# A change to a kernel

A Trainium2 kernel in raw Bass. Each change is traced through the code before it is run; then its result is given, and at the end why.

## The inputs

From the reference program:

~~~python
D_MODEL = 2048
BATCH = 1
SEQ = 256
DEPTH = 1
HEAD_DIM = 128
N_HEADS_A = 8
N_HEADS_B = 8
D_A = N_HEADS_A * HEAD_DIM
D_B = N_HEADS_B * HEAD_DIM
D_MIX = D_A + D_B
IDX_HEADS = 16
IDX_DIM = 64
DSA_TOPK_MAX = 256
MOBA_BLOCK = 256
MOBA_TOPK_MAX = 3
DSA_Q_CHUNK = 64
MOBA_Q_CHUNK = 16
RMS_EPS = 1e-6
NEG_INF = -1e30
COL_WIDTHS = [D_A, D_A, D_A, D_A,
              IDX_HEADS * IDX_DIM, IDX_DIM, IDX_HEADS,
              D_B, D_B, D_B, D_B]
D_IN = sum(COL_WIDTHS)
COL_SPLITS = [int(s) for s in np.cumsum(COL_WIDTHS)[:-1]]
D_MIX_2 = D_MODEL
RWKV_HEAD = 64
RWKV_WIDTH = D_MIX_2 // 2
RWKV_HEADS = RWKV_WIDTH // RWKV_HEAD
DECAY_LORA = 64
AAA_LORA = 64
GATE_LORA = 160
GN_EPS = 64e-5
QK_NOPE = 128
QK_ROPE = 64
V_HEAD = 128
MLA_WIDTH = D_MIX_2 - RWKV_WIDTH
MLA_HEADS = MLA_WIDTH // V_HEAD
Q_LORA = 512
KV_LORA = 512
ROPE_THETA = 10000.0
Q_BLOCK = 128
D_FF = 5632
CONV_W = 3
NORM_EPS = 1e-6
NEG_INF_2 = -1e30
D_IN_2 = sum(IN_SPLITS)
def setup_inputs(seed=0):
    out = dict(first_inputs(seed))
    for name, value in second_inputs(seed + 1).items():
        if name != "x":
            out[name + "_2"] = value
    return out
def setup_inputs(seed=0):
    import zlib
    import numpy as np
    out = dict(_drawn_inputs(seed))
    spreads = {}
    factors = {'b_ada': 5.589,
     'g_norm': 4.218,
     'q_norm_a': 8.0,
     'k_norm_a': 8.0,
     'k_norm_idx': 5.782,
     'q_norm_b': 8.0,
     'k_norm_b': 8.0,
     'rwkv_w2_2': 64.0,
     'rwkv_k_k_2': 27.481,
     'rwkv_gn_w_2': 16.184,
     'rwkv_gn_b_2': 45.61,
     'mla_q_norm_g_2': 8.0,
     'mla_kv_norm_g_2': 5.574,
     'ffn_conv_b_2': 27.61,
     'rwkv_k_a_2': 5.085,
     'rwkv_r_k_2': 3.729,
     'ffn_norm_g_2': 7.636}
    for name, (base, spread) in spreads.items():
        noise = np.random.default_rng([zlib.crc32(name.encode()), seed]).standard_normal(out[name].shape)
        drawn = base * np.exp(spread * noise) if base else spread * noise
        out[name] = jnp.asarray(drawn.astype(out[name].dtype))
    for name, factor in factors.items():
        out[name] = (out[name] * factor).astype(out[name].dtype)
    return out
~~~

## The kernel

This version passes the check below. Parts that the changes do not touch are left out, as marked.

~~~python
from contextlib import ExitStack
import numpy as np
import concourse.bass as bass
from concourse import mybir
F32 = mybir.dt.float32
F32R = mybir.dt.float32r
I32 = mybir.dt.int32
ALU = mybir.AluOpType
ACT = mybir.ActivationFunctionType
AX_X = mybir.AxisListType.X
ds = bass.ds
P = 128
L = 256
TT = L // P
D = 2048
KT = D // P
# ... lines 17 to 20 left out
IDX_COL = 4 * D_A
KW_COL = IDX_COL + IDX_HEADS * IDX_DIM
# ... lines 23 to 27 left out
NSLOT = 4
PK = 4
PIECES = KT // PK
CH = 512
# ... lines 32 to 92 left out
def build(nc, a, out):
    ctx = ExitStack()
    with ctx:
# ... lines 96 to 99 left out
        BANK = [ctx.enter_context(nc.psum_tensor(f"bank{i}", [P, 512], F32)) for i in range(8)]
# ... lines 101 to 105 left out
        WR = sb("WR", 4096, NSLOT, PK * CH)
        WL = sb("WL", 4096, NSLOT, PK * CH, dt=F32R)
        WH = sb("WH", 12288, 2, PK * CH, dt=F32R)
        HX = sb("HX", 16384, 2, KT, L, dt=F32R)
        HH, HL = HX[:, 0], HX[:, 1]
# ... lines 111 to 123 left out
        used = [0]
        def at(off, *shape):
# ... lines 126 to 128 left out
            used[0] = off + n
# ... lines 130 to 176 left out
        CA = at(4608, KT, 32)
        ada_w = [at(8192 + PK * CH * i, PK * CH) for i in range(4)]
        gate_sum = at(19200, CH)
        xT = at(0, KT, L)
        c_rows = at(16896, P)
        gate_row = at(22016, D)
        CW = at(24224, KT, 32)
# ... lines 184 to 215 left out
        HX2 = sb("HX2", 27088 + 13744, 2, KT, L, dt=F32R)
# ... lines 217 to 260 left out
        AH = sb("AH", 16384, 2, PK, L, dt=F32R)
        AL = sb("AL", 18432, 2, PK, L, dt=F32R)
# ... lines 263 to 265 left out
        HX3 = sb("HX3", 27088 + 11312, 2, KT, L, dt=F32R)
# ... lines 267 to 272 left out
        piece_done = sem("piece_done")
        lo_ready_dve = sem("lo_ready_dve")
        half_done = sem("half_done")
# ... lines 276 to 300 left out
        hi_ready, lo_ready, ht_ready, a_ready, c_wide = map(
            sem, ["hi_ready", "lo_ready", "ht_ready", "a_ready", "c_wide"])
# ... lines 303 to 428 left out
        n_wo = n_gate + KT
# ... lines 430 to 454 left out
        def tiles_of(n):
            return PK
        def nth(n):
            return n - sum(whole(m) for m in range(n))
        n_end = n_dn + 4 * (FT // PK)
# ... lines 460 to 465 left out
        def lows_before(n):
            split = [m for m in range(n) if not whole(m)]
            both = sum(shared(m) for m in split)
            return 2 * len(split) - both, both
        def low_part(eng, n, s, more, ready):
            w = (s, width_of(n), tiles_of(n))
            eng.wait_ge(hi_ready, more * 2 + (2 * nth(n) + s + 1))
            eng.tensor_tensor(half(WL, n % NSLOT, *w), half(WR, n % NSLOT, *w), half(WH, nth(n) % 2, *w),
# ... lines 474 to 490 left out
        def view(tensor, at_slot, width, k=PK):
            return tensor[:, at_slot, :].rearrange("p (k n) -> p k n", k=k)[:, :, 0:width]
        def half(tensor, at_slot, s, width, k):
            return view(tensor, at_slot, width, k)[:, s * k // 2:(s + 1) * k // 2, :]
        @block.sync
        def _(sp):
            def load(n, src, width, k=PK, shift=0):
                if n >= NSLOT or not isinstance(shift, int):
                    sp.wait_ge(piece_done, shift + (n - NSLOT + 1))
                sp.dma_start(view(WR, n % NSLOT, width, k), src).then_inc(piece_in[n % NSLOT], 16)
            def chunk(n, w, c0, width, shift=0):
                for q in range(PIECES):
                    src = w[q * PK * P:(q + 1) * PK * P, ds(c0, width)]
                    load(n + q, src.rearrange("(k p) n -> p k n", p=P), width, shift=shift)
            w_ada, w_in, w_out = a["w_ada"][0], a["w_in"][0], a["w_out"][0]
            def ada_row(n, k, c0):
                if n >= NSLOT:
                    sp.wait_ge(piece_done, n - NSLOT + 1)
                sp.dma_start(WR[:, n % NSLOT, :], w_ada[k * P:(k + 1) * P, c0:c0 + D]).then_inc(piece_in[n % NSLOT], 16)
            w_mod = w_ada[:, 0:2 * D].rearrange("(i k p) (h c n) -> i c p k h n", k=2, p=P, h=2, c=4)
            def ada_quarter(m, first, end):
                for i in range(first, end):
# ... lines 513 to 518 left out
            def in_piece(q, i):
                c0, width = ((KW_COL, P), (0, CH), (IDX_COL, CH), (CH, CH), (IDX_COL + CH, CH))[i]
                src = w_in[q * PK * P:(q + 1) * PK * P, c0:c0 + width]
                load(n_in + IN_PIECES * q + i, src.rearrange("(k p) n -> p k n", p=P), width)
# ... lines 523 to 531 left out
            for q in range(4):
                in_piece(q, 0)
                in_piece(q, 1)
                for i, (first, end) in enumerate(((0, 3), (3, 4), (4, 6))):
                    if q < 3:
                        ada_quarter(q + 1, first, end)
# ... lines 538 to 544 left out
            for k in range(KT):
# ... lines 546 to 554 left out
            def low_rank(n, name, p0, r0, r):
                sp.wait_ge(piece_done, n - NSLOT + 1)
# ... lines 557 to 559 left out
            for n, w, width in ((n_uq, w_uq, 2 * (DH + ROPE)), (n_ukv, w_ukv, 4 * DH)):
                for j in range(4):
                    load(n + j, w[:, j * width:(j + 1) * width].rearrange("(k p) n -> p k n", p=P), width)
            low_rank(n_g2, "rwkv_g2_2", 0, 0, P)
            low_rank(n_g2 + 1, "rwkv_g2_2", 0, P, 32)
            for m, (c, q) in enumerate(WO2_ORDER):
# ... lines 566 to 569 left out
                src = a["w_out_2"][0][q * PK * P:(q + 1) * PK * P, c * CH:(c + 1) * CH]
# ... lines 571 to 575 left out
            with sp.Fori(0, FT // PK) as i:
                for c in range(4):
                    src = wd[ds(i * (PK * P), PK * P), c * CH:(c + 1) * CH]
                    load(n_dn + c, src.rearrange("(k p) n -> p k n", p=P), CH, shift=i * PIECES)
            for s in range(2):
                for t in range(TT):
                    sp.wait_ge(fin_ready, TT * s + t + 1)
                    o = slice(s * D // 2, (s + 1) * D // 2)
# ... lines 584 to 586 left out
        def _(pool):
# ... lines 588 to 609 left out
            def lows(first, end):
                with pool.Fori(0, (end - first) // PIECES) as i:
                    for q in range(PIECES):
                        low(first + q, i * PIECES)
# ... lines 614 to 632 left out
            pool.wait_ge(piece_done, n_low)
# ... lines 634 to 649 left out
            pool.wait_ge(rk_ready, 1)
            pool.wait_ge(piece_done, n_g2)
            pool.wait_ge(kk_ready, 1)
            def fold(dst, src):
                own.link(pool.tensor_tensor(dst, src[:, 0:N], src[:, N:2 * N], ALU.add))
            def half_blocks(dst, compare):
                own.link(pool.affine_select(out=block_tmp, in_=head_ones, compare_op=compare, fill=0.0, base=0,
                                            pattern=[[1, P]], channel_multiplier=-1))
                fold(dst, block_tmp)
            half_blocks(below, ALU.is_gt)
            half_blocks(upto_diag, ALU.is_ge)
            def level_mask(dst, b, odd):
                own.link(pool.memset(block_tmp, 0.0))
                v = block_tmp.rearrange("p (j two m) -> p j two m", two=2, m=b)[:, :, odd, :]
                nb, at_row = P // (2 * b), (1 - odd) * b
                own.link(pool.memset(v, 1.0))
                own.link(pool.affine_select(out=v, in_=v, compare_op=ALU.is_ge, fill=0.0, base=-at_row,
                                            pattern=[[-2 * b, nb], [0, b]], channel_multiplier=1))
                own.link(pool.affine_select(out=v, in_=v, compare_op=ALU.is_ge, fill=0.0, base=at_row + b - 1,
                                            pattern=[[2 * b, nb], [0, b]], channel_multiplier=-1))
                fold(dst, block_tmp)
            level_mask(level0, 1, 0)
            for m in range(LEVELS):
                level_mask(level[m], 1 << m, 1)
            pool.memset(small[:, 508:509], 0.0).then_inc(scan_masks, 1)
            P_, S_ = Steps(pe_step, pe_names), Steps(pe_state, pe_state_names)
            D_, L_ = Steps(dve_step, dve_names), Steps(pool_step, pool_names)
            def below_level(m, s, c):
                if c >= 1:
                    P_.wait(pool, f"T{m}_{s}", c - 1)
                L_.mark(pool.tensor_tensor(LM[s][m - 1], LBr[c % 2][s][:, :, 1, :],
                                           level[m].unsqueeze(1).to_broadcast([P, 4, N]), ALU.mult), f"M{m}_{s}")
            for c in range(NCH):
                for s in range(2):
                    D_.wait(pool, f"LB_{s}", c)
                    below_level(1, s, c)
                    if c >= 2:
                        S_.wait(pool, f"U_{s}", c - 2)
                    z = Zi[c % 2][s]
                    L_.mark(pool.tensor_tensor(z, LBr[c % 2][s][:, :, 1, :], level[0].unsqueeze(1).to_broadcast([P, 4, N]),
                                               ALU.mult), f"Zm_{s}")
                    L_.wait(pool, f"Zm_{s}", c)
                    L_.mark(pool.tensor_tensor(z, z, I2.unsqueeze(1).to_broadcast([P, 4, N]), ALU.add), f"Z0_{s}")
                    for m in range(2, LEVELS):
                        below_level(m, s, c)
            own.link(pool.memset(head_sel, 0.0))
            for g in range(4):
                v = head_sel.rearrange("p (h m) -> p h m", h=2)
                own.link(pool.affine_select(out=v, in_=v, compare_op=ALU.not_equal, fill=1.0, base=-32 * g,
                                            pattern=[[-16, 2], [0, N]], channel_multiplier=1))
            pool.memset(small[:, 509:510], 0.0).then_inc(sel_set, 1)
            for g in range(4):
                k = slice(8 + 2 * g, 10 + 2 * g)
                pool.wait_ge(y_hi, g + 1)
                pool.tensor_tensor(HL[:, k, :], YMT[:, 2 * g:2 * g + 2, :], HH[:, k, :], ALU.subtract).then_inc(ht_ready, 1)
                if g == 1:
                    low(n_wo2)
            for m in range(1, PIECES):
                low(n_wo2 + m)
            lows(n_wo2 + PIECES, n_dn)
            lows(n_dn, n_end)
# ... lines 711 to 716 stand in the diff
                    pe.wait_ge(lo_ready_dve, more + (by_dve + 1))
                elif k % (pk // 2) == 0:
                    pe.wait_ge(lo_ready, more * (1 if shared(n) else 2) + (by_pool + k // (pk // 2) + 1))
            def done(k, last, pk=PK):
                if k == pk // 2 - 1:
                    last.then_inc(half_done, 1)
                elif k == pk - 1:
                    last.then_inc(piece_done, 1)
            def arrived(n):
                pe.wait_ge(piece_in[n % NSLOT], 16 * (n // NSLOT + 1))
            def product(out, stat, mov, start, stop):
# ... lines 728 to 745 stand in the diff
                    for k in range(pk):
                        kk = q * pk + k
                        begin(kk)
                        split(n + q, k, more, pk)
                        for f in range(width // P):
                            o = slice(f * P, (f + 1) * P)
                            last = product(BANK[2 * pair + f // 2][:, (f % 2) * L:(f % 2 + 1) * L],
                                           (wh[:, k, o], wl[:, k, o]), (HH[:, kk, :], HL[:, kk, :]),
                                           kk == 0 and f % 2 == 0, kk == KT - 1)
                        done(k, last, pk)
# ... lines 756 to 775 stand in the diff
                    o = slice(32 * g, 32 * g + 32)
                    last = pe.matmul(bank[o, :], CW[:, k, :], WR[:, n % NSLOT, g * CH:(g + 1) * CH], start=k == 0,
                                     stop=k == KT - 1)
                last.then_inc(piece_done, 1)
            def mod_piece(n):
                i = n % 8
                pe.wait_ge(ada_in[n % 4], 32 * (n // 4 + 1))
                if i == 0 and n >= 8:
                    pe.wait_ge(mod_ready, n // 8)
                for g in range(4):
                    o = slice(32 * g, 32 * g + 32)
                    last = pe.matmul(BANK[0][o, :], CA[:, 2 * i + g // 2, :], ada_w[n % 4][:, g * CH:(g + 1) * CH],
                                     start=i == 0, stop=i == 7)
                last.then_inc(ada_done, 1)
            def mod_cols(m):
                pe.wait_ge(row_took, m + 1)
                for j in range(4):
                    last = pe.matmul(BANK[0][:, 2 * j:2 * j + 2], mod_row[:, j * P:(j + 1) * P], half_col,
                                     start=True, stop=True)
                last.then_inc(mod_cols_ready, 1)
            def piece(n, q, token, first, width):
                if token:
                    i = (n - n_in) % IN_PIECES
                    if q == 3 and i == 3:
                        pe.wait_ge(act_took, 4)
                    elif q or i == 3:
                        pe.wait_ge(qsum_took, 4 * q + (2 if i == 3 else 0))
                wh, wl = view(WH, nth(n) % 2, width), view(WL, n % NSLOT, width)
                for k in range(PK):
                    kk = q * PK + k
                    if kk % 2 == 0:
                        pe.wait_ge(ht_ready, kk // 2 + 1)
                    split(n, k)
                    if token:
                        for t in range(TT):
                            o = slice(t * P, (t + 1) * P)
                            last = product(BANK[first + t][:, 0:width], (HH[:, kk, o], HL[:, kk, o]),
                                           (wh[:, k, :], wl[:, k, :]), k == 0, k == PK - 1)
                    else:
                        for f in range(width // P):
                            o = slice(f * P, (f + 1) * P)
                            last = product(BANK[first + f // 2][:, (f % 2) * L:(f % 2 + 1) * L],
                                           (wh[:, k, o], wl[:, k, o]), (HH[:, kk, :], HL[:, kk, :]),
                                           kk == 0 and f % 2 == 0, kk == KT - 1)
                    done(k, last)
            def to_feature(src, g, first, base, scaled=False):
                bank = BANK[first + (base + g) % 2]
                if base + g >= 2:
                    pe.wait_ge(xT_taken, 2 * (base + g - 1))
                for f in range(2):
                    for t in range(TT):
                        o = bank[:, f * L + t * P:f * L + (t + 1) * P]
                        x = src[:, t, (2 * g + f) * P:(2 * g + f + 1) * P]
                        last = (pe.matmul(o, x, diag[:, t, :], start=True, stop=True) if scaled else
                                pe.transpose(o, x, ident[:]))
                last.then_inc(xT_ready, 1)
            def all_to_feature(src, kt, first, base):
                for g in range(kt // 2):
                    to_feature(src, g, first, base)
            def taken(ht, *turn):
                def begin(kk):
                    if kk % 2 == 0:
                        if turn and kk // 2 + 2 < 8:
                            turn[0](kk // 2 + 2)
                        pe.wait_ge(ht_ready, ht + kk // 2 + 1)
                return begin
            pe.wait_ge(consts_set, 1)
            pe.wait_ge(c_in, 16)
            pe.transpose(BANK[7][:, 0:KT], c_rows[0:KT, :], ident[0:KT, 0:KT]).then_inc(cT_ready, 1)
# ... lines 845 to 865 left out
            for q in range(4):
                more = 8 * (q + 1)
                mod_cols(q)
                for i, (token, first, width) in enumerate(((False, 1, P), (True, 2, CH), (False, 4, CH), (True, 2, CH), (False, 6, CH))):
# ... lines 870 to 872 left out
                    piece(n_in + IN_PIECES * q + i, q, token, first, width)
# ... lines 874 to 893 left out
            def index_from(s):
                def begin(kk):
                    if kk % 2 == 1:
                        index_step(s + kk // 2)
                return begin
# ... lines 899 to 907 left out
            def first_heads(c):
                def begin(kk):
                    if kk == (6, 10)[c]:
                        if c == 0:
                            pe.wait_ge(kb_ready, 1)
                        turn_heads(0, c)
                return begin
            for b in range(2):
                for j in range(8):
# ... lines 917 to 919 left out
                    begin = lambda kk: None
                    if b == 0 and j in (2, 3):
                        begin = first_heads(j - 2)
                    elif b == 0 and j in (5, 6):
                        begin = index_from(8 * (j - 5))
                    tok_chunk(n_br + PIECES * j, j % 2, CH, more=b * (8 * PIECES), begin=begin)
# ... lines 926 to 952 left out
            def gate_chunk(g):
                o = slice(32 * g, 32 * g + 1)
# ... lines 955 to 974 left out
            def beside_out(c):
                if c == 0:
                    return y_turned
                def begin(kk):
                    if kk in (6, 10):
                        turn_x(2 * (c - 1) + (kk == 10), 16, 0)
                return begin
            for c in range(4):
                if c >= 2:
                    pe.wait_ge(x_updated, 2 * (c - 1))
                tok_chunk(n_wo + PIECES * c, c % 2, CH, begin=beside_out(c))
# ... lines 986 to 988 left out
            def last_turns(base, updated, ht):
                def begin(kk):
                    if kk in (4, 6):
                        turn_x(6 + (kk == 6), base, updated)
                    if kk % 2 == 0:
                        pe.wait_ge(ht_ready, ht + kk // 2 + 1)
                return begin
            pe.wait_ge(x_updated, 6)
            wide_chunk(n_wag, 6, 3 * P, begin=last_turns(16, 0, 16), hx=HX2)
            row_of(1, 1)
            pe.wait_ge(xT_taken, 2 * 24)
            for j in range(3):
                if j == 2:
                    pe.wait_ge(act_took, ACT_RKV + 2)
                tok_chunk(n_c + PIECES * j, (2, 1, 2)[j], C_WIDTH[j], hx=HX2)
            def rkv_chunk(i, j):
# ... lines 1005 to 1012 left out
                wide_chunk(n_rkv + PIECES * j, 4 * j, CH, more=i * (2 * PIECES), hx=HX2)
# ... lines 1014 to 1029 left out
            for g in range(4):
                if g == 2:
                    pe.wait_ge(xT_taken, 2 * 29)
                for f in range(2):
                    for q in range(2):
                        rows_ = slice(64 * q, 64 * q + 64)
# ... lines 1036 to 1040 left out
                else:
                    last.then_inc(piece_done, 2)
            pe.wait_ge(rw_small_took, 4)
            for part, (n, stride) in enumerate(((n_uq, 192), (n_uq + 2, 192), (n_ukv, 256), (n_ukv + 2, 256))):
# ... lines 1045 to 1065 left out
                width = stride - P
                for m in range(2):
                    for t in range(TT):
                        for k in range(4):
                            last = pe.matmul(BANK[2 + t][:, 2 * m * width:2 * (m + 1) * width].rearrange("p (h n) -> p h n", h=2),
# ... lines 1071 to 1073 left out
                    last.then_inc(piece_done, 1)
# ... lines 1075 to 1086 left out
            def gate_rank(g):
# ... lines 1088 to 1103 left out
                else:
                    last.then_inc(piece_done, 2)
# ... lines 1106 to 1122 left out
            halves = (slice(0, N), slice(N, P))
            chunk_of = lambda v, c: v[:, :, c * C:(c + 1) * C]
            def four(s, bank, c0, width, *terms):
                o = BANK[4 * s + bank][:, c0:c0 + 4 * width].rearrange("p (q n) -> p q n", q=4)
# ... lines 1127 to 1170 left out
                    elif m == 2:
                        AS_.wait(pe, f"P1_{s}", c)
                        D_.wait(pe, f"Z{LEVELS - 1}_{s}", c)
                        S_.mark(four(s, 2, 4 * N, N, (of_pair(Zi[par][s]), of_pair(P1[s]))), f"U_{s}")
                    elif m == 3:
                        AS_.wait(pe, f"U_{s}", c)
                        S_.mark(four(s, 2, 0, N, *([(of_pair(ST[s]), of_set(r_, s))] if c else []), (of_pair(Us[s]), lb(s, 0)),
                                     (of_pair(Vp[par][s]), ak(s, 0))), f"Y_{s}")
                if m == 3 and c < NCH - 1:
                    for s in range(2):
                        tok = lambda i: (lambda h, q: BKt[par][s][h, (4 * i + q) * N:(4 * i + q + 1) * N])
                        S_.mark(four(s, 3, 0, N, (tok(0), of_pair(Us[s])), (tok(1), of_pair(Vp[par][s]))), f"S_{s}")
            pe.wait_ge(ops_ready, 5)
            pe.wait_ge(scan_masks, 1)
            for c in range(NCH):
                par = c % 2
                products(c)
                for m in range(1, LEVELS):
                    for s in range(2):
                        L_.wait(pe, f"M{m}_{s}", c)
                        if m == 1:
                            D_.wait(pe, f"X0_{s}", c)
                        else:
                            A_.wait(pe, f"X{m - 1}_{s}", c)
                        if m == 4 and c >= 1:
                            DS_.wait(pe, f"Sum_{s}", c - 1)
                        P_.mark(four(s, 3, 0, N, (of_pair(LM[s][m - 1]), of_pair(Xi[s]))), f"T{m}_{s}")
                    if c >= 1 and m < 3:
                        state_step(m, c - 1)
                    for s in range(2):
                        D_.wait(pe, f"T{m}_{s}", c)
                        if m == 1:
                            L_.wait(pe, f"Z0_{s}", c)
                            D_.wait(pe, f"AK_{s}", c)
                        if m < LEVELS - 1:
                            P_.mark(four(s, 0, 0, N, (of_pair(Zi[par][s]), of_pair(T2[s]))), f"X{m}_{s}")
                        P_.mark(four(s, 1, 0, N, (of_pair(T2[s]), of_pair(Zi[par][s]))), f"Z{m}_{s}")
                    if c >= 1 and m == 3:
                        state_step(m, c - 1)
                    if c == NCH - 1 and m == 4:
                        state_step(1, c)
            for m in (2, 3):
                state_step(m, NCH - 1)
            for s in range(2):
                AS_.wait(pe, f"Y_{s}", NCH - 1)
            pe.wait_ge(g_copied, 4)
            for g in range(4):
                pe.matmul(BANK[g][:, :], head_ones, YR[:, 2 * g:2 * g + 2, :], start=True, stop=True) \
                    .then_inc(y_sum, 1)
            def y_squares():
                for g in range(4):
                    pe.wait_ge(y_sq, g + 1)
                    last = pe.matmul(BANK[0][32 * g:32 * g + 32, :], head_rows, YQ[:, 2 * g:2 * g + 2, :], start=True, stop=True)
                last.then_inc(y_sum, 1)
            def y_spread():
                pe.wait_ge(y_rstd_sq, 1)
                pe.wait_ge(sel_set, 1)
                for g in range(4):
                    o = slice(32 * g, 32 * g + 32)
                    pe.matmul(BANK[g][:, :], head_sel[o, :], y_scale[o, :], start=True, stop=True).then_inc(y_sum, 1)
            def out2_piece(m, begin=lambda kk: None):
# ... lines 1232 to 1246 stand in the diff
            def recurred(kk):
                if kk % 2 == 0:
                    pe.wait_ge(g_took, kk + 2)
            out2_piece(0, attended)
            y_squares()
            out2_piece(1, attended)
            y_spread()
            for m in range(2, 4):
                out2_piece(m)
            pe.wait_ge(y_normed, 2)
            for m in range(4, 6):
                out2_piece(m)
            for m in range(6, 8):
                out2_piece(m, recurred)
            for m in range(8, 4 * PIECES):
                if m == 12:
                    pe.wait_ge(x_updated, 8 + 4)
                if m in (9, 10, 11, 12, 13, 14):
                    turn_x(m - 9, 35, 8)
                out2_piece(m)
            def turns3(kk):
                last_turns(35, 8, 28)(kk)
                if kk == 12:
                    row_of(7, 2)
            def gate_up(i, begin=lambda kk: None):
                pe.wait_ge(raw_taken, i * 4 + RAW_C)
                wide_chunk(n_gu, 0, CH, more=i * (2 * PIECES), begin=begin, hx=HX3)
                if isinstance(i, int):
                    pe.wait_ge(row_ready_taken, 2)
                pe.wait_ge(up_taken, i * 4 + 1)
                wide_chunk(n_gu + PIECES, 4, CH, more=i * (2 * PIECES), hx=HX3)
            gate_up(0, begin=turns3)
            with pe.Fori(1, FF // CH) as i:
                gate_up(i)
            def down(g, first, final, more=0):
                pe.wait_ge(a_ready, more + (g + 1))
                for c in range(4):
                    if first and c % 2 == 0:
# ... lines 1285 to 1297 stand in the diff
                down(2, False, False, more=i * 2)
            down(9, False, False)
            down(10, False, True)
        @block.scalar
        def _(act):
            own = Chain(act, act_chain_s)
            act.dma_start(c_rows[0:KT, :], a["c"][0].rearrange("(a n) -> a n", n=P)).then_inc(c_in, 16)
            for t in range(TT):
                act.dma_start(X[:, t, :], a["x"][0, t * P:(t + 1) * P, :]).then_inc(x_in, 16)
            def high(n, more=0, first=lambda s: None):
                for s in range(2):
                    first(s)
                    if s == 0:
                        act.wait_ge(piece_in[n % NSLOT], more * (16 // NSLOT) + 16 * (n // NSLOT + 1))
                    if nth(n) >= 2 or not isinstance(more, int):
                        if s == 0:
                            act.wait_ge(half_done, more + (nth(n) - 1))
                        else:
                            act.wait_ge(piece_done, more + (SPLIT[nth(n) - 2] + 1))
                    w = (s, width_of(n + more if isinstance(more, int) else n), tiles_of(n))
                    act.activation(half(WH, nth(n) % 2, *w), half(WR, n % NSLOT, *w), ACT.Copy).then_inc(hi_ready, 1)
            def rest_then_next(n, more=0, following=True, rest=True):
                for q in (2, 3, 4, 5)[0 if rest else 2:4 if following else 2]:
                    high(n + q, more)
            def sqrt_of(dst, src):
                return act.activation(dst, src, ACT.Sqrt)
            def read_chunk(n, pair, dsts, func=ACT.Copy, more=0, width=CH, parts=P):
                act.wait_ge(piece_done, more + (n + PIECES))
                for t, dst in enumerate(dsts):
                    act.activation(dst, BANK[2 * pair + t][0:parts, 0:width], func).then_inc(act_took, 1)
            act.wait_ge(cT_ready, 1)
            act.activation(cs, BANK[7][:, 0:KT], ACT.Silu).then_inc(cs_ready, 1)
            act.wait_ge(rows_clear, 1)
            load_params(act, PARAMS[:18])
            act.wait_ge(x_in, 32)
            for t in range(TT):
                act.activation(XN[t], X[:, t, :], ACT.Square, accum_out=ss[:, t:t + 1]).then_inc(ssq_ready, 1)
            act.wait_ge(var_ready, 1)
            sqrt_of(rstd, rstd).then_inc(rstd_ready, 1)
            act.wait_ge(rstd_ready, 1)
            act.activation(XN[1], X[:, 1, :], ACT.Copy, scale=rstd[:, 1:2]).then_inc(xn_ready, 1)
            for g in range(8):
                act.wait_ge(xT_ready, g + 1)
                act.activation(xT[:, 2 * g:2 * g + 2, :].rearrange("p f n -> p (f n)"), BANK[4 + g % 2][:, :],
                               ACT.Copy).then_inc(xT_taken, 2)
            def take_feature(dsts, base, gains=None, first=4):
                for g in range(len(dsts) // 2):
                    act.wait_ge(xT_ready, base + g + 1)
                    for f in range(2):
                        k = 2 * g + f
                        act.activation(dsts[k], BANK[first + (base + g) % 2][:, f * L:(f + 1) * L], ACT.Copy,
                                       scale=gains[k] if gains else 1.0).then_inc(xT_taken, 1)
            def take_one(hf, g, base, ht, gains):
                act.wait_ge(xT_ready, base + g + 1)
                if g >= 2:
                    act.wait_ge(ht_ready, ht + g - 1)
                for f in range(2):
                    act.activation(hf[:, g % 2, f, :], BANK[4 + (base + g) % 2][:, f * L:(f + 1) * L], ACT.Copy,
                                   scale=gains[2 * g + f]).then_inc(xT_taken, 1)
            def take_split(hf, groups, base, ht, n, gains=None, biases=None):
                for g in range(groups):
# ... lines 1359 to 1372 left out
            for q in range(4):
# ... lines 1374 to 1382 left out
                if q == 3:
                    act.wait_ge(piece_done, n + 1)
# ... lines 1385 to 1389 left out
            def take_stage(i):
                act.wait_ge(piece_done, n_in + 3 * IN_PIECES + 2 * i + 2)
                for t in range(TT):
                    act.activation(stage[:, i, t, :], BANK[2 + t][:, :], ACT.Copy).then_inc(act_took, 1)
            def take_queries(j):
                act.wait_ge(piece_done, n_in + 3 * IN_PIECES + 2 * j + 3)
# ... lines 1396 to 1432 left out
            for b in range(2):
                more = b * (8 * PIECES)
                for j in range(8):
                    if b == 0 and j < 2:
                        continue
                    n, pair = n_br + PIECES * j, j % 2
                    scoring = b == 0 and j in (5, 6)
                    relus = lambda p: dict(first=lambda s: index_relu(8 * (j - 5) + 2 * p + s)) if scoring else {}
# ... lines 1441 to 1449 left out
                    if j < 4:
                        if j >= 2:
                            act.wait_ge(headT_ready, b * 4 + (j - 1))
                        read_chunk(n, pair, [stage[:, j % 2, t, :] for t in range(TT)], more=more)
                    elif j < 6:
                        read_chunk(n, pair, [V1[:, ds(b, 1), t, (j - 4) * CH:(j - 3) * CH].rearrange("p o n -> p (o n)")
                                             for t in range(TT)], more=more)
                    else:
                        read_chunk(n, pair, [Z1[:, ds(b, 1), t, (j - 6) * CH:(j - 5) * CH].rearrange("p o n -> p (o n)")
# ... lines 1459 to 1461 left out
            act.wait_ge(piece_done, n_gate)
            act.dma_start(gate_row, a["b_ada"][0:1, 2 * D:3 * D].to_broadcast([P, D])).then_inc(bgate_in, 16)
            def take_y(g):
                act.wait_ge(xT_ready, 8 + g + 1)
                act.activation(HH[:, 2 * g:2 * g + 2, :].rearrange("p k n -> p (k n)"), y_bank(g)[:, :],
                               ACT.Copy).then_inc(xT_taken, 2)
            def gate_then_high(h):
                if h in Y_TURNS:
                    take_y(Y_TURNS.index(h))
                if h == 2 * HEADS - 1:
                    act.wait_ge(piece_done, n_gate + KT)
# ... lines 1473 to 1490 left out
            gains2 = [col("attn_norm_g_2", k) for k in range(KT)]
# ... lines 1492 to 1512 left out
            for j in range(3):
                rest_then_next(n_c + PIECES * j)
                act.wait_ge(piece_done, n_c + PIECES * (j + 1))
# ... lines 1516 to 1535 left out
            def low_rank_out(r):
                if r % 4 < 3:
                    act.wait_ge(rw_small, r % 4 + 1)
                else:
                    act.wait_ge(piece_done, n_low + 2)
# ... lines 1541 to 1547 left out
            take_feature([KPT[:, k, :] for k in range(2)], 24, first=2)
            for q, name in enumerate(("mla_q_norm_g_2", "mla_kv_norm_g_2")):
                take_feature([CT[:, 4 * q + k, :] for k in range(4)], 25 + 2 * q, [col(name, k) for k in range(4)], first=2)
# ... lines 1551 to 1553 left out
            for part in range(4):
# ... lines 1555 to 1559 left out
                act.wait_ge(piece_done, n_uq + 2 * (part + 1))
# ... lines 1561 to 1583 left out
            def gate_out(g):
# ... lines 1585 to 1588 left out
                else:
                    act.wait_ge(piece_done, n_wo2)
# ... lines 1591 to 1628 left out
            for g in range(4):
                act.activation(HH[:, 8 + 2 * g:10 + 2 * g, :], YMT[:, 2 * g:2 * g + 2, :], ACT.Copy).then_inc(y_hi, 1)
# ... lines 1631 to 1647 left out
            gains3 = [col("ffn_norm_g_2", k) for k in range(KT)]
# ... lines 1649 to 1671 left out
            with act.Fori(0, FT // PK - 1) as i:
                rest_then_next(n_dn, i * PIECES)
            rest_then_next(n_dn + PIECES * (FT // PK - 1), following=False)
# ... lines 1675 to 1678 left out
        def _(dve):
            own = Chain(dve, dve_chain_s)
            def inverse_mean(dst, src, width, eps=EPS):
                own.link(dve.tensor_scalar(dst, src, 1.0 / width, eps, ALU.mult, ALU.add))
# ... lines 1683 to 1694 left out
            def split_one(hf, g, base, first, hx=HX):
                k = slice(first + 2 * g, first + 2 * g + 2)
                dve.wait_ge(xT_taken, 2 * (base + g + 1))
                own.link(dve.tensor_copy(hx[:, 0, k, :], hf[:, g % 2]))
                dve.tensor_tensor(hx[:, 1, k, :], hf[:, g % 2], hx[:, 0, k, :], ALU.subtract).then_inc(ht_ready, 1)
            def ht_split(hf, groups, base, first):
                for g in range(groups):
                    split_one(hf, g, base, first)
            def spread_c(dst):
                dve.tensor_copy(dst, cs.unsqueeze(2).to_broadcast([P, KT, 32])).then_inc(c_wide, 1)
# ... lines 1705 to 1720 left out
            for q in range(4):
                o = slice(4 * q, 4 * q + 4)
                dve.wait_ge(mod_cols_ready, q + 1)
                own.link(dve.tensor_tensor(two_rows(mod[:, 0:2 * KT])[:, :, o],
                                           BANK[0][:, 0:8].rearrange("p (j h) -> p h j", h=2),
                                           two_rows(col("b_ada", 0, 2 * KT))[:, :, o], ALU.add))
                dve.scalar_tensor_tensor(out=gs[:, o], in0=mod[:, KT + 4 * q:KT + 4 * q + 4], scalar=1.0,
                                         in1=col("g_norm", 4 * q, 4), op0=ALU.add, op1=ALU.mult).then_inc(mod_ready, 1)
                for g in (2 * q, 2 * q + 1):
                    k = slice(2 * g, 2 * g + 2)
                    dve.wait_ge(x_scaled, 2 * (g + 1))
                    own.link(dve.tensor_copy(HH[:, k, :], xT[:, k, :]))
                    dve.tensor_tensor(HL[:, k, :], xT[:, k, :], HH[:, k, :], ALU.subtract).then_inc(ht_ready, 1)
                if q < 3:
                    if q:
                        dve.wait_ge(qsum_took, 4 * q)
                    for i in range(2):
                        dve.wait_ge(piece_done, n_in + IN_PIECES * q + 2 * i + 2)
# ... lines 1739 to 1819 left out
            dve.wait_ge(piece_done, n_gate)
# ... lines 1821 to 1825 left out
            def split_y(g):
                k = slice(2 * g, 2 * g + 2)
                dve.wait_ge(xT_taken, 2 * (8 + g + 1))
                dve.tensor_tensor(HL[:, k, :], y_bank(g)[:, :].rearrange("p (k n) -> p k n", k=2), HH[:, k, :],
# ... lines 1830 to 1845 left out
            for c in range(4):
# ... lines 1847 to 1849 left out
                dve.wait_ge(piece_done, n_wo + PIECES * (c + 1))
# ... lines 1851 to 1898 left out
            dve.wait_ge(piece_done, n_wag + PIECES)
# ... lines 1900 to 1931 left out
            with dve.Fori(0, 3) as i:
                own.enter(i, 6)
                for j in range(2):
                    dve.wait_ge(piece_done, i * (2 * PIECES) + (n_rkv + PIECES * (j + 1)))
# ... lines 1936 to 1949 left out
            dve.wait_ge(piece_done, n_low)
# ... lines 1951 to 2059 left out
            for g in range(4):
# ... lines 2061 to 2064 left out
                k = slice(2 * g, 2 * g + 2)
                own.link(dve.tensor_tensor(two(YR, g), two(YR, g), two(G, g), ALU.mult))
                own.link(dve.tensor_copy(HH[:, k, :], YR[:, k, :]))
                dve.tensor_tensor(HL[:, k, :], YR[:, k, :], HH[:, k, :], ALU.subtract).then_inc(g_took, 2)
            for c in range(4):
                dve.wait_ge(piece_done, n_wo2 + WO2_END[c])
# ... lines 2071 to 2084 left out
            def split_hidden(g, dyn=None):
                tile = AC[:, PK * g:PK * (g + 1), :] if dyn is None else AC[:, ds(dyn * (2 * PK) + PK * g, PK), :]
                own.link(dve.tensor_copy(AH[:, g % 2], tile))
                dve.tensor_tensor(AL[:, g % 2], tile, AH[:, g % 2], ALU.subtract).then_inc(a_ready, 1)
# ... lines 2089 to 2094 left out
            def gate_up(i):
                dve.wait_ge(piece_done, i * (2 * PIECES) + (n_gu + PIECES))
# ... lines 2097 to 2118 left out
                dve.wait_ge(piece_done, i * (2 * PIECES) + (n_gu + 2 * PIECES))
# ... lines 2120 to 2134 left out
            with dve.Fori(0, 4) as i:
                own.enter(i, 2)
                for g in (2, 3):
                    down_lows(g - 1, i * 2)
                    dve.wait_ge(piece_done, i * (2 * PIECES) + (n_dn + PIECES * (g - 1)))
# ... lines 2140 to 2142 left out
            dve.wait_ge(piece_done, n_dn + PIECES * 9)
            split_hidden(10)
            down_lows(10)
            for c in range(4):
                dve.wait_ge(piece_done, n_end - 3 + c)
# ... lines 2148 to 2153 left out
            for s in range(2):
                for t in range(TT):
                    o = slice(s * D // 2, (s + 1) * D // 2)
# ... lines 2157 to 2177 left out
~~~

## The check

Each version is built for the chip and then run in the instruction-level simulator with its race detector on. The run must end, and the outputs must be finite and agree with the reference within bounds. A version can fail by a data race, a semaphore race, a deadlock, NaN or inf, wrong values, a read of memory that it has not written, or a refusal by the build. The simulator fills memory that was never written with NaN and refuses most reads of bytes that still belong to an earlier tile.

## Change 1, to the kernel above

~~~diff
--- before.py
+++ after.py
@@ -711,6 +711,8 @@
         CONSTS = 1 + 4 + 2 * HEADS + 1
         @block.tensor
         def _(pe):
+            def highs(n, s, more=0):
+                pe.wait_ge(hi_ready, more * 2 + (2 * nth(n) + s + 1))
             def split(n, k, more=0, pk=PK):
                 by_pool, by_dve = lows_before(n)
                 if k == pk // 2 and shared(n):
@@ -728,18 +730,37 @@
                 pe.matmul(out, stat[0], mov[0], start=start, stop=False, skip_group_check=True)
                 pe.matmul(out, stat[0], mov[1], start=False, stop=False, skip_group_check=True)
                 return pe.matmul(out, stat[1], mov[0], start=False, stop=stop, skip_group_check=True)
-            def tok_chunk(n, pair, width, more=0, begin=lambda kk: None, rot=0, hx=HX):
+            def high_product(out, hx, kk, t, w, start):
+                o = slice(t * P, (t + 1) * P)
+                pe.matmul(out, hx[:, 0, kk, o], w, start=start, stop=False, skip_group_check=True)
+                return pe.matmul(out, hx[:, 1, kk, o], w, start=False, stop=False, skip_group_check=True)
+            def low_product(out, hx, kk, t, w, stop):
+                return pe.matmul(out, hx[:, 0, kk, t * P:(t + 1) * P], w, start=False, stop=stop, skip_group_check=True)
+            def high_used(s, last):
+                if s == 0:
+                    last.then_inc(half_done, 1)
+            def used(s, last):
+                if s == 1:
+                    last.then_inc(piece_done, 1)
+            def tok_chunk(n, pair, width, more=0, begin=lambda kk: None, hx=HX):
                 for q in range(PIECES):
                     wh, wl = view(WH, nth(n + q) % 2, width), view(WL, (n + q) % NSLOT, width)
-                    for k in range(PK):
-                        kk = q * PK + k
-                        begin(kk)
-                        split(n + q, k, more)
-                        for t in range(TT):
-                            o = slice(t * P, (t + 1) * P)
-                            last = product(BANK[2 * pair + t][:, 0:width], (hx[:, 0, (kk + rot) % KT, o], hx[:, 1, (kk + rot) % KT, o]),
-                                           (wh[:, k, :], wl[:, k, :]), kk == 0, kk == KT - 1)
-                        done(k, last)
+                    for s in range(2):
+                        ks = range(s * PK // 2, (s + 1) * PK // 2)
+                        for k in ks:
+                            kk = q * PK + k
+                            begin(kk)
+                            if k == ks[0]:
+                                highs(n + q, s, more)
+                            for t in range(TT):
+                                last = high_product(BANK[2 * pair + t][:, 0:width], hx, kk, t, wh[:, k, :], kk == 0)
+                        high_used(s, last)
+                        split(n + q, ks[0], more)
+                        for k in ks:
+                            kk = q * PK + k
+                            for t in range(TT):
+                                last = low_product(BANK[2 * pair + t][:, 0:width], hx, kk, t, wl[:, k, :], kk == KT - 1)
+                        used(s, last)
             def feat_chunk(n, pair, width, more=0, begin=lambda kk: None, pk=PK):
                 for q in range(KT // pk):
                     wh, wl = view(WH, nth(n + q) % 2, width, pk), view(WL, (n + q) % NSLOT, width, pk)
@@ -756,20 +777,25 @@
             def wide_chunk(n, first, width, more=0, begin=lambda kk: None, hx=HX):
                 for q in range(PIECES):
                     wh, wl = view(WH, nth(n + q) % 2, width), view(WL, (n + q) % NSLOT, width)
-                    for k in range(PK):
-                        kk = q * PK + k
-                        begin(kk)
-                        split(n + q, k, more)
-                        for f0 in range(0, width // P, 2):
-                            pair = range(f0, min(f0 + 2, width // P))
-                            for f in pair:
-                                pe.matmul(BANK[(first + f) % 8][:, :].rearrange("p (h n) -> p h n", h=2),
-                                          wh[:, k, f * P:(f + 1) * P], hx[:, :, kk, :],
-                                          start=kk == 0, stop=False, skip_group_check=True)
-                            for f in pair:
+                    for s in range(2):
+                        ks = range(s * PK // 2, (s + 1) * PK // 2)
+                        for k in ks:
+                            kk = q * PK + k
+                            begin(kk)
+                            if k == ks[0]:
+                                highs(n + q, s, more)
+                            for f in range(width // P):
+                                last = pe.matmul(BANK[(first + f) % 8][:, :].rearrange("p (h n) -> p h n", h=2),
+                                                 wh[:, k, f * P:(f + 1) * P], hx[:, :, kk, :],
+                                                 start=kk == 0, stop=False, skip_group_check=True)
+                        high_used(s, last)
+                        split(n + q, ks[0], more)
+                        for k in ks:
+                            kk = q * PK + k
+                            for f in range(width // P):
                                 last = pe.matmul(BANK[(first + f) % 8][:, 0:L], wl[:, k, f * P:(f + 1) * P], hx[:, 0, kk, :],
                                                  start=False, stop=kk == KT - 1, skip_group_check=True)
-                        done(k, last)
+                        used(s, last)
             def ada_piece(n, k, bank):
                 arrived(n)
                 for g in range(4):
@@ -1232,15 +1258,22 @@
                 c, q = WO2_ORDER[m]
                 n = n_wo2 + m
                 wh, wl = view(WH, nth(n) % 2, CH), view(WL, n % NSLOT, CH)
-                for k in range(PK):
-                    kk = q * PK + k
-                    begin(kk)
-                    split(n, k)
-                    for t in range(TT):
-                        o = slice(t * P, (t + 1) * P)
-                        last = product(BANK[(4, 6, 0, 6)[c] + t][:, :], (HH[:, kk, o], HL[:, kk, o]),
-                                       (wh[:, k, :], wl[:, k, :]), kk == KT // 2, kk == KT // 2 - 1)
-                    done(k, last)
+                for s in range(2):
+                    ks = range(s * PK // 2, (s + 1) * PK // 2)
+                    for k in ks:
+                        kk = q * PK + k
+                        begin(kk)
+                        if k == ks[0]:
+                            highs(n, s)
+                        for t in range(TT):
+                            last = high_product(BANK[(4, 6, 0, 6)[c] + t][:, :], HX, kk, t, wh[:, k, :], kk == KT // 2)
+                    high_used(s, last)
+                    split(n, ks[0])
+                    for k in ks:
+                        kk = q * PK + k
+                        for t in range(TT):
+                            last = low_product(BANK[(4, 6, 0, 6)[c] + t][:, :], HX, kk, t, wl[:, k, :], kk == KT // 2 - 1)
+                    used(s, last)
             def attended(kk):
                 if kk % 2 == 0:
                     pe.wait_ge(ht_ready, 24 + (kk - 8) // 2 + 1)
@@ -1285,13 +1318,23 @@
                         pe.wait_ge(*((raw_taken, RAW_C + FT) if c == 0 else (up_taken, FT + 1)))
                     n = n_dn + 4 * g + c
                     wh, wl = view(WH, nth(n) % 2, CH), view(WL, n % NSLOT, CH)
-                    for k in range(PK):
-                        split(n, k, more * PIECES)
-                        for t in range(TT):
-                            o = slice(t * P, (t + 1) * P)
-                            last = product(BANK[2 * c + t][:, :], (AH[:, g % 2, k, o], AL[:, g % 2, k, o]),
-                                           (wh[:, k, :], wl[:, k, :]), first and k == 0, final and k == PK - 1)
-                        done(k, last)
+                    for s in range(2):
+                        ks = range(s * PK // 2, (s + 1) * PK // 2)
+                        highs(n, s, more * PIECES)
+                        for k in ks:
+                            for t in range(TT):
+                                o = slice(t * P, (t + 1) * P)
+                                pe.matmul(BANK[2 * c + t][:, :], AH[:, g % 2, k, o], wh[:, k, :],
+                                          start=first and k == 0, stop=False, skip_group_check=True)
+                                last = pe.matmul(BANK[2 * c + t][:, :], AL[:, g % 2, k, o], wh[:, k, :],
+                                                 start=False, stop=False, skip_group_check=True)
+                        high_used(s, last)
+                        split(n, ks[0], more * PIECES)
+                        for k in ks:
+                            for t in range(TT):
+                                last = pe.matmul(BANK[2 * c + t][:, :], AH[:, g % 2, k, t * P:(t + 1) * P], wl[:, k, :],
+                                                 start=False, stop=final and k == PK - 1, skip_group_check=True)
+                        used(s, last)
             down(0, True, False)
             with pe.Fori(0, 4) as i:
                 down(1, False, False, more=i * 2)
~~~

### Trace

1. The diff in order.
- `highs(n, s, more)` is new: PE waits on `hi_ready` for half `s` of piece `n`.
- `high_product`, `low_product`, `high_used`, `used` are new. They split the three-term product and move the increments of `half_done` and `piece_done`.
- `tok_chunk` loses `rot`. It now runs per half: high terms from `WH`, then `half_done`, then `split`, then low terms from `WL`, then `piece_done`. Banks are 2*pair+t.
- `wide_chunk` has the same reordering over banks (first+f)%8.
- `out2_piece` has the same, with start at kk=8 and stop at kk=7, on banks (4,6,0,6)[c]+t.
- `down` has the same, with `AH`/`AL` and banks 2c+t.

2. Increment counts. Per piece, `high_used` fires only for s=0 and `used` only for s=1. That is one `half_done` and one `piece_done` per piece, equal to `done` at k=1 and k=3. Totals are unchanged, so no count goes short.

3. Do the waits for the lows still have the right number? `split(n, ks[0])` is called with k=0 and k=2. At k=0, `k % (pk // 2) == 0` gives `lo_ready >= more*(1 or 2) + by_pool + 0 + 1`. At k=2 it waits on `lo_ready_dve` when `shared(n)`, otherwise on `lo_ready` with +1+1. The old loop called it at every k, but k=1 and k=3 matched neither branch. Every low half is waited for before its `wl` is read.

4. Do the high reads have a producer? The old path reached `hi_ready` through the subtraction. The new `highs` waits `more*2 + (2*nth(n)+s+1)`, the number `low_part` uses. ACT increments `hi_ready` once per half in `high`, in the order s=0, s=1. For nth=10, s=0 needs 21, which is the first increment after ten pieces. `WH` is written before PE reads it. In `down`, `more*PIECES` goes to both `highs` and `split`, as before.

5. PSUM accumulation. `tok_chunk` at q=0, s=0: k=0 starts on each bank 2*pair+t, and the second high matmul, k=1 and then the lows of k=0,1 all accumulate. At q=2 nothing starts. At q=3, s=1 the low term of kk=15 stops and is the last write. The sum holds the same three terms: hi·hi, lo·hi, hi·lo. In `wide_chunk` the start write covers 512 columns of the bank and the later low write covers 0:L of it, so those columns already have their bits set. For width 384, f runs 0,1,2 and all three banks are started at kk=0. In `out2_piece`, kk=8 starts; kk=7 is k=3 of q=1, in s=1, and stops on the low term. In `down`, `first and k == 0` starts each of the eight banks once. Values are preserved if the operands are.

6. Callbacks. `begin(kk)` still runs for ascending kk, before the high terms that read `hx`. The low terms read `hx[:, 0, kk]`, already covered by the same wait. Work that `begin` inserts now precedes the low terms of its half; `last` is reassigned afterwards by a product, so the increments still sit on chunk matmuls. The local name `used` hides the list `used = [0]` only inside the PE body, where `at` is not redefined. Every printed call of `tok_chunk` omits `rot`.

7. What does `half_done` release? Its printed consumer is ACT's `high(n)` for s=0: `act.wait_ge(half_done, more + (nth(n) - 1))`, followed by a write of `half(WH, nth(n) % 2, 0, ...)`. Take nth = 10, 11, 12 for consecutive pieces A, B, C. Pieces A and C share WH slot 0. `high(C)` s=0 waits for `half_done >= 11`, and the eleventh increment is the one for A. The write therefore needs every reader of A's first half in WH slot 0 to be finished at that increment.

8. Who reads A's first half of `WH`? PE reads it in the high matmuls. The engine that makes the lows reads it too: `eng.tensor_tensor(half(WL, ...), half(WR, ...), half(WH, nth(n) % 2, *w),` with `eng.wait_ge(hi_ready, ...)` for s=0. For s=0 this is Pool, since `split` at k=0 always takes `lo_ready`.
In the old order PE ran `split(n, 0)`, waiting on `lo_ready` for that half, before the k=1 matmul that carried `half_done`. So `half_done` implied that Pool's subtraction had finished.
In the new order `high_used(0, last)` stands ahead of `split(n + q, ks[0], more)`. PE needs only `hi_ready`, at the same value Pool waits for. PE and Pool then run side by side and `half_done` says nothing about Pool.

9. Does another edge order Pool's read of A before ACT's write for C? ACT waits on `piece_in` for C. That DMA waits on `piece_done` of the piece four back, which is older than A. ACT's preceding `high(B)` s=1 waits on `piece_done` of the split piece before A, again older. `high` as printed has no wait on `lo_ready`. PE's increments before A's `half_done` cover lows only up to the piece before A. The callbacks of `first` concern index scores and most calls pass nothing. In the four changed loops nothing orders the pair.

10. Can they overlap in time? A half is 2*512 = 1024 elements per partition for Pool. The Trainium skill's GPSIMD reference gives about 2.6 cycles per element for a two-input op at 1.2 GHz, so about 2.2 µs. PE's high part for the half is 2 k × 2 t × 2 = 8 matmuls of 512 columns. By the skill's TensorE page that is about 8 × 0.216 = 1.7 µs if warm and at bf16 rate; the F32R rate is not stated. Pool may also be behind. ACT can thus write C's high half under Pool's read of A's, giving A's low part wrong data. Even without overlap in one schedule, the accesses remain unordered.

11. The second half. `high(C)` s=1 waits on `piece_done` of A, which `used(1, last)` raises after `split(n, 2)` and the low matmuls. That wait covers the Pool or DVE read of the second half. The slots of `WR` and `WL` are also released by `piece_done`, after all lows. These close. The fault is confined to the first half, but it recurs in `tok_chunk`, `wide_chunk`, `out2_piece` and `down`.

12. Weighing. Counts, PSUM groups and operand legality hold, and no circular wait appears. The early `half_done` leaves ACT's rewrite of the first half of `WH` unordered with Pool's `tensor_tensor` read of it. Wrong values could follow from the same fault, but the race detector would meet the unordered pair first, at the first `tok_chunk` pieces. The forecast is a data race on `WH`.

Verdict before the run: it fails with a data race (chance of passing: 5 in 100).

### Result

The version failed with a data race.

~~~text
RaceCondition: Single-core race (core 0)
WRITE(WH_52) without proper synchronization with prior op READ(WH_52) which is Pool instruction #74, but this WRITE is only synchronized with Pool instructions through #73.
Prior Instruction I-743 :  PL TensorTensor wait:S[hi_ready]>=R[Pool_tmp_740] out=[dt.float32r@WL_51_set:[[8192, 128], [1, 1024]]] in=[dt.float32@WR_50_set:[[8192, 128], [1, 1024]], dt.float32r@WH_52_set:[[4096, 128], [1, 1024]]] op=AluOpType.subtract  update:S[lo_ready]++1
Current Instruction I-10196 : ACT Activation wait:S[half_done]>=21 out=[dt.float32r@WH_52_set:[[4096, 128], [1, 1024]]] in=[dt.float32@WR_50_set+4096:[[8192, 128], [1, 1024]], 0, 1, 0] func=ActivationFunctionType.Copy  update:S[hi_ready]++1
~~~

## Trying a fix

Steps 7 to 9 found this. Pool #74 reads `WH_52` at slot 0, half 0, and updates `lo_ready`; ACT I-10196 overwrites it after `half_done` >= 21. A repair needs `half_done` on the last low matmul, behind `split`, in all four loops.

~~~diff
--- before.py
+++ after.py
@@ -737,10 +737,6 @@
             def low_product(out, hx, kk, t, w, stop):
                 return pe.matmul(out, hx[:, 0, kk, t * P:(t + 1) * P], w, start=False, stop=stop, skip_group_check=True)
-            def high_used(s, last):
-                if s == 0:
-                    last.then_inc(half_done, 1)
             def used(s, last):
-                if s == 1:
-                    last.then_inc(piece_done, 1)
+                last.then_inc(piece_done if s else half_done, 1)
             def tok_chunk(n, pair, width, more=0, begin=lambda kk: None, hx=HX):
                 for q in range(PIECES):
@@ -755,5 +751,4 @@
                             for t in range(TT):
                                 last = high_product(BANK[2 * pair + t][:, 0:width], hx, kk, t, wh[:, k, :], kk == 0)
-                        high_used(s, last)
                         split(n + q, ks[0], more)
                         for k in ks:
@@ -789,5 +784,4 @@
                                                  wh[:, k, f * P:(f + 1) * P], hx[:, :, kk, :],
                                                  start=kk == 0, stop=False, skip_group_check=True)
-                        high_used(s, last)
                         split(n + q, ks[0], more)
                         for k in ks:
@@ -1268,5 +1262,4 @@
                         for t in range(TT):
                             last = high_product(BANK[(4, 6, 0, 6)[c] + t][:, :], HX, kk, t, wh[:, k, :], kk == KT // 2)
-                    high_used(s, last)
                     split(n, ks[0])
                     for k in ks:
@@ -1329,5 +1322,4 @@
                                 last = pe.matmul(BANK[2 * c + t][:, :], AL[:, g % 2, k, o], wh[:, k, :],
                                                  start=False, stop=False, skip_group_check=True)
-                        high_used(s, last)
                         split(n, ks[0], more * PIECES)
                         for k in ks:
~~~

The low matmul that now carries `half_done` follows PE's wait on `lo_ready`, so ACT's rewrite is ordered after Pool's read. High products still precede that wait. Each piece keeps one `half_done` and one `piece_done`, and both stand behind the same waits and callbacks as before change 1, plus the `hi_ready` wait of `highs`, which the wait for the lows already implies, so no new cycle should arise. The remaining risk is a second race: a callback or first bank write that leaned on the former earlier wait for the lows. The printed waits make that unlikely. Chance of passing: 84 in 100.

The patched version passed the check.

The run confirms that the early increment was the fault; the patched version was not run on a chip. The patch cures it and keeps the high products ahead of the `lo_ready` wait, but gives up the early release of `WH` to ACT. "A repair needs `half_done` on the last low matmul" is too strong: the first low matmul also stands behind `split`, and the lows do not read `WH`. No loop was tested alone.

## Why change 1 failed

A release must cover every reader of the buffer that no other wait orders before the rewrite, not only the reads of the engine that raises it; the rule comes from the code and the message. The original kernel put the increment on the k=1 product, after `split` at k=0, so it implied that Pool's read was complete. A chip could be harmed too: the Trainium skill's overview describes engines as ordered only by semaphores, so ACT could replace values under Pool's read. Actual corruption was not run.

The trace in hindsight. The forecast of a data race was right. Steps 7 to 9 decided it and hold: the `half_done` consumer, Pool as second reader of `WH`, and no other edge. Recounted: nth 12 waits for 11, the increment of nth 10; the message shows the same relation at nth 22, value 21, nth 20. Step 10's arithmetic recomputes, but its times are estimates, and the race does not need them. Step 9 rested partly on left-out ACT lines; the result shows that no hidden edge orders the pair. Step 11's clearing of the second half fits the patched version, which still releases it by `piece_done` after the lows.

To carry over. When a reordering moves a semaphore increment ahead of a wait, list every engine that reads the buffer it releases, and check that the increment, or another wait ahead of the rewrite, still implies that each of those reads is complete, not only the incrementing engine's own.
